# A change to a kernel

A Trainium2 kernel in raw Bass. Each change is traced through the code before it is run; then its result is given, and at the end why.

## The inputs

From the reference program:

~~~python
D_MODEL = 1024
BATCH = 1
SEQ = 256
DEPTH = 2
CTX_LEN = 256
GRID_W = 64
N_MOD = 9
D_FF = 2816
NORM_EPS = 1e-6
RWKV_HEAD = 64
D_RWKV = 3 * D_MODEL // 4
RWKV_HEADS = D_RWKV // RWKV_HEAD
DECAY_RANK = 64
ICLR_RANK = 64
GATE_RANK = 128
DECAY_SCALE = 0.606531
GN_EPS = 64e-5
D_FOURIER = D_MODEL // 4
FOURIER_GROUPS = 4
FOURIER_GROUP = D_FOURIER // FOURIER_GROUPS
D_A_IN = 3 * D_RWKV + DECAY_RANK + ICLR_RANK + GATE_RANK
D_EVEN_IN = D_A_IN + D_FOURIER
D_MIX_EVEN = D_RWKV + D_FOURIER
D_CONV = 3 * D_MODEL // 4
CONV_WIDTH = 31
POOL_WIDTHS = (2, 4, 8, 16)
D_POOL = D_MODEL // 4
POOL_GROUP = D_POOL // len(POOL_WIDTHS)
D_ODD_IN = 2 * D_CONV + D_POOL
D_MIX_ODD = D_CONV + D_POOL
DN_ALPHA = (2.0 * DEPTH) ** 0.25
DN_BETA = (8.0 * DEPTH) ** -0.25
LN_EPS = 1e-5
RG_WIDTH = D_MODEL
RG_BLOCKS = 16
RG_BLOCK = RG_WIDTH // RG_BLOCKS
CONV_W = 4
RG_C = 8.0
GLA_HEADS = 4
GLA_DK = (D_MODEL // 2) // GLA_HEADS
GLA_DV = D_MODEL // GLA_HEADS
GLA_RANK = 16
MLA_V = 128
def setup_inputs(seed=0):
    out = dict(first_inputs(seed))
    for name, value in second_inputs(seed + 1).items():
        if name != "x":
            out[name + "_2"] = value
    return out
def setup_inputs(seed=0):
    import zlib
    import numpy as np
    out = dict(_drawn_inputs(seed))
    spreads = {}
    factors = {'ctx': 3.627,
     'c_ctx': 5.616,
     'e_k_k': 6.907,
     'e_gn_w': 6.038,
     'e_gn_b': 8.0,
     'o_conv_b': 8.0,
     'o_cnorm_g': 4.989,
     'o_pool_scale': 3.985,
     'mod_b_2': 4.684,
     'conv_b_2': 8.0,
     'rg_ba_2': 31.733,
     'rg_bx_2': 8.0,
     'gla_wa2_2': 3.402,
     'gla_ba_2': 8.0,
     'gla_norm_g_2': 8.0,
     'q_norm_g_2': 8.0,
     'kv_norm_g_2': 8.0}
    for name, (base, spread) in spreads.items():
        noise = np.random.default_rng([zlib.crc32(name.encode()), seed]).standard_normal(out[name].shape)
        drawn = base * np.exp(spread * noise) if base else spread * noise
        out[name] = __import__('jax').numpy.asarray(drawn.astype(out[name].dtype))
    for name, factor in factors.items():
        out[name] = (out[name] * factor).astype(out[name].dtype)
    return out
~~~

## The kernel

This version passes the check below. Parts that the changes do not touch are left out, as marked.

~~~python
from contextlib import ExitStack
import numpy as np
import concourse.bass as bass
from concourse import mybir
ALU = mybir.AluOpType
ACT = mybir.ActivationFunctionType
AX = mybir.AxisListType
F32 = mybir.dt.float32
I32 = mybir.dt.int32
P = 128
D = 1024
DT = D // P
S = 256
# ... lines 14 to 18 left out
PRE = 4
# ... lines 20 to 23 left out
HD = 64
# ... lines 25 to 44 left out
    parts, at, n = [], {}, 0
    def add(name, a):
        nonlocal n
        full = np.zeros((P, a.shape[1]), np.float32)
        full[:a.shape[0]] = a
        parts.append(full)
        at[name] = (n, a.shape[1])
        n += a.shape[1]
# ... lines 53 to 75 left out
        both = np.concatenate([pick(u) for u in up], 1)
# ... lines 77 to 101 left out
        for of in names:
# ... lines 103 to 107 left out
        self.eng, self.sem, self.n = eng, sem, 0
# ... lines 109 to 115 left out
def build(nc, t, out, table_at, stop=None):
    stop = STOP if stop is None else stop
    with ExitStack() as ctx:
        def sb(name, shape, dt=F32):
            return ctx.enter_context(nc.sbuf_tensor(name, shape, dt))
        def sem(name):
            return ctx.enter_context(nc.semaphore(name))
# ... lines 123 to 132 left out
        SIL = sb("SIL", [P, 2, 2 * S])
        RS = sb("RS", [P, 2 * S])
# ... lines 135 to 138 left out
        PSF = ctx.enter_context(nc.psum_tensor("PS", [P, 8 * 512], F32))
        PS = [PSF[:, 512 * i:512 * (i + 1)] for i in range(8)]
# ... lines 141 to 154 left out
        def vec(name, i, n=1):
            a = VEC_AT[name] + i
            return VEC[:, a:a + n]
# ... lines 158 to 169 left out
        s_w = [sem(f"weights_loaded{i}") for i in range(2)]
        s_mm = sem("dense_tile_done")
        s_ev = sem("dense_tile_read")
# ... lines 173 to 176 left out
        s_xr = sem("x_ready")
# ... lines 178 to 182 left out
        count = {"w": 0, "t": PRE, "silu": 0}
        def ffn(gu, down, T, groups, mod, k, scale):
            tiles = 2 if T == S else 4
            sec = dict(kind="ffn", gu=gu.rearrange("(k p) n -> p k n", p=P), down=down.rearrange("(k p) n -> p k n", p=P),
                       T=T, groups=groups, w0=count["w"], t0=count["t"], silu0=count["silu"], per=tiles, mod=mod, k=k,
                       scale=scale)
# ... lines 189 to 216 left out
        def wide(c, kt, cols=2 * P):
            return wslot(c)[:, 0:kt * cols].rearrange("p (k n) -> p k n", k=kt)
# ... lines 219 to 241 left out
        YO = X[:, 1, 0:RT]
# ... lines 243 to 268 left out
        def bank(t, s, g=0):
# ... lines 270 to 345 left out
        def rwkv_ups(sp, t1):
            sp.wait_ge(s_mm, t1)
            sp.dma_start(WUP[0:HD], t["e_w_up"][0].rearrange("d r n -> r d n")).then_inc(s_mix, 16)
            sp.dma_start(WUP[HD:P], t["e_a_up"][0].rearrange("d r n -> r d n")).then_inc(s_mix, 16)
        def proj_pe(pe, mm, sec, rhs):
            idx = sec["t0"]
            for j, (src, tiles) in enumerate(sec["chunks"]):
                c = sec["w0"] + j
                pe.wait_ge(s_w[c % 2], 32 * (c // 2 + 1))
                kt, n_ = src.shape[1], src.shape[2]
                for q in tiles:
                    pe.wait_ge(s_ev, idx - 3)
                    x = rhs(idx - sec["t0"])
                    m_ = min(P, n_ - q * P)
                    for k in range(kt):
                        last = mm(PS[idx % 4][0:m_, 0:S], wide(c, kt, n_)[:, k, q * P:q * P + m_], x(k),
                                  start=(k == 0), stop=(k == kt - 1))
                    last.then_inc(s_mm, 1)
                    idx += 1
# ... lines 365 to 489 left out
        def rwkv_pe(pe, mm, ph):
# ... lines 491 to 515 left out
            for r in range(3):
                if r:
                    pe.wait_ge(s_pa if r == 1 else s_post, 1)
                for g in range(3):
                    pe.wait_ge(s_ev, idx - 3)
                    src = YO if r == 0 else PT1
# ... lines 522 to 545 left out
            pe.wait_ge(s_ev, m["pc"]["t0"])
            proj_pe(pe, mm, m["pc"], lambda i: lambda k: ZO[:, k])
        def rwkv_scan_act(act, A, seq):
# ... lines 549 to 574 left out
            for n in range(n0, n0 + CH):
# ... lines 576 to 594 left out
                for t in range(NT):
                    act.wait_ge(s_pp[t], e_pe.after(n, "KBT"))
                    A(part(KHT, t), flat(t, 1, 0), ACT.Copy)
                    A(part(BHT, t), flat(t, 1, 1), ACT.Copy, scale=-1.0).then_inc(s_va[t], 1)
                for t in range(NT):
                    act.wait_ge(s_pp[t], e_pe.after(n, "VT"))
                    A(part(VT1, t), flat(t, 1, 0), ACT.Copy)
                    vt = flat(t, 1, 0).rearrange("p (q f e) -> p q f e", q=TQ, f=2)
                    for f in range(2):
                        for g in range(2):
                            ins = A(cols4(VT0)[half(g), qs(t), f], vt[half(f), :, g], ACT.Copy)
# ... lines 606 to 618 left out
        def rwkv_act(act, A, link, ph):
            m = mixers["rwkv"]
            nsh = 0
            for seq in range(2):
                sec = m["pa" if seq == 0 else "pb"]
                n_tiles = sec["t1"] - sec["t0"]
                for i in range(n_tiles):
                    idx = sec["t0"] + i
                    act.wait_ge(s_mm, idx + 1)
                    if seq == 1 and i >= 20:
                        A(U_[:, i - 20], PS[idx % 4][:, 0:S], ACT.Copy).then_inc(s_ev, 1)
# ... lines 630 to 632 left out
                    A(ZP[:, nsh % 2, 1:S + 1], PS[idx % 4][:, 0:S], ACT.Copy).then_inc(s_ev, 1)
# ... lines 634 to 636 left out
                for d in range(2):
                    for q in range(RT):
# ... lines 639 to 642 left out
                        A(SG[:, i % 2], PS[idx % 4][:, 0:S], ACT.Sigmoid, bias=vec("e_w0", RT * d + q))\
                            .then_inc(s_ev, 1)
                        act.wait_ge(s_mm, idx + 2)
                        A(KA[d][:, q], PS[(idx + 1) % 4][:, 0:S], ACT.Sigmoid, bias=vec("e_a0", RT * d + q))\
# ... lines 647 to 661 left out
            for g in range(3):
                act.wait_ge(s_mm, idx + 1)
                ins = A(PT2[:, 2 * g:2 * g + 2], PS[idx % 4][:, :].rearrange("p (a b) -> p a b", a=2), ACT.Sqrt,
                        bias=eps["gn"], scale=1.0 / HD)
                ins.then_inc(s_ev, 1)
                idx += 1
            A(GD, GD, ACT.Sigmoid).then_inc(s_pa, 1)
            idx = m["post"] + 12
            for tt in range(2):
                act.wait_ge(s_mm, idx + 1)
                A(F1[:, tt], PS[idx % 4][:, :].rearrange("p (a b) -> p a b", a=2), ACT.Copy).then_inc(s_ev, 1)
                idx += 1
        def rwkv_scan_dve(dve, V, seq):
            lat = seq == 1
            eye = tab("eye64")
            def mask(name):
                return tab(name).rearrange("p (d e) -> p d e", d=2).unsqueeze(1).to_broadcast([P, TQ, 2, HD])
            def out(dst, t, s):
                return V.tensor_copy(cols4(dst)[:, qs(t)], outs(t, s))
            def out_and_eye(dst, t, s):
                return V.tensor_tensor(cols4(dst)[:, qs(t)], outs(t, s),
                                       eye.unsqueeze(1).unsqueeze(1).to_broadcast([P, TQ, 2, HD]), ALU.add)
# ... lines 684 to 700 left out
            for n in range(n0, n0 + CH):
                more = n + 1 < n0 + CH
                for t in range(NT):
# ... lines 704 to 706 left out
                    V.tensor_tensor(cols4(N2I)[:, qs(t)], cols4(N2)[:, qs(t)],
                                    eye.unsqueeze(1).unsqueeze(1).to_broadcast([P, TQ, 2, HD]), ALU.add)\
# ... lines 709 to 747 left out
                for t in range(NT):
# ... lines 749 to 754 left out
                    V.tensor_tensor(cols4(MST)[:, qs(t)], cols4(MST)[:, qs(t)],
                                    WC[:, n % 2, qs(t)].unsqueeze(3).to_broadcast([P, TQ, 2, HD]), ALU.mult)\
# ... lines 757 to 763 left out
        def rwkv_scan_pool(pool, seq):
            lat = seq == 1
            G = nc.gpsimd
            def chunk(n, d):
                c = n % CH if d == 0 else CH - 1 - n % CH
                return slice(c * HD, (c + 1) * HD)
# ... lines 770 to 785 left out
            def with_eye(t, n):
                pool.wait_ge(s_vf[t], e_masked.after(n, "MD"))
                G.tensor_tensor(cols4(IMD)[:, qs(t)], cols4(MD)[:, qs(t)],
                                tab("eye64").unsqueeze(1).unsqueeze(1).to_broadcast([P, TQ, 2, HD]), ALU.add)\
# ... lines 790 to 796 left out
            for n in range(n0, n0 + CH):
# ... lines 798 to 803 left out
                for name, of, to in (("ETR", ETR, ETI), ("ET2", ET2, ET2I)):
                    for t in range(NT):
                        pool.wait_ge(s_vd[t], e_dve.after(n, name))
                        G.tensor_tensor(cols4(to)[:, qs(t)], cols4(of)[:, qs(t)],
                                        tab("eye64").unsqueeze(1).unsqueeze(1).to_broadcast([P, TQ, 2, HD]), ALU.add)\
# ... lines 809 to 816 left out
        def rwkv_dve(dve, V, link, ph):
            m = mixers["rwkv"]
            DS = 0.606531
            link(V.tensor_scalar(MU[:, 0], vec("e_mu", 0, 20), -1.0, 1.0, ALU.mult, ALU.add))
            link(V.tensor_scalar(MU[:, 1], vec("e_mu", 0, 20), 0.5, None, ALU.mult))
            link(V.tensor_scalar(OKA[:, :], vec("e_k_a", 0, RT), -1.0, 1.0, ALU.mult, ALU.add))
# ... lines 823 to 828 left out
            for seq in range(2):
                sec = m["pa" if seq == 0 else "pb"]
                kinds = list(range(6, 19)) if seq == 0 else list(range(20))
                for i, f in enumerate(kinds):
                    idx = sec["t0"] + i
# ... lines 834 to 843 left out
                for d in range(2):
                    for q in range(RT):
# ... lines 846 to 851 left out
                        else:
                            link(V.tensor_scalar(P65[:, :, 1:HD + 1], ts4, -DS, None, ALU.mult))
                            V.tensor_tensor(Q_[1][:, q], P65[:, :, HD:HD + 1].to_broadcast([P, 4, HD + 1]), P65,
# ... lines 855 to 858 left out
                for d in range(2):
                    for q in range(RT):
                        ins = V.tensor_scalar(KD[d][:, q], KA[d][:, q], vec("e_k_a", q), OKA[:, q:q + 1], ALU.mult,
# ... lines 862 to 864 left out
                for q in range(RT):
                    ins = V.tensor_scalar(K_[:, q], K_[:, q], vec("e_k_k", q), None, ALU.mult)
# ... lines 867 to 893 left out
            for q in range(RT):
                ins = V.tensor_scalar(YO[:, q], YO[:, q], vec("e_gn_w", q), vec("e_gn_b", q), ALU.mult, ALU.add)
# ... lines 896 to 898 left out
            for q in range(RT):
                ins = V.tensor_scalar(PT1[:, q], PT1[:, q], vec("e_r_k", q), None, ALU.mult)
# ... lines 901 to 903 left out
                dve.wait_ge(s_mm, idx + 1)
                pv = PS[idx % 4][:, :].rearrange("p (a b) -> p a b", a=2)
                V.tensor_tensor(PT2[:, 2 * g:2 * g + 2], V_[:, 2 * g:2 * g + 2], pv, ALU.mult).then_inc(s_ev, 1)
                idx += 1
            dve.wait_ge(s_ev, idx)
            link(V.tensor_tensor(YO, YO, PT2, ALU.add))
            for g in range(3):
                dve.wait_ge(s_mm, idx + 1)
                pv = PS[idx % 4][:, :].rearrange("p (a b) -> p a b", a=2)
                V.tensor_tensor(ZO[:, 2 * g:2 * g + 2], YO[:, 2 * g:2 * g + 2], pv, ALU.mult).then_inc(s_ev, 1)
                idx += 1
            idx += 2
            dve.wait_ge(s_mm, idx + 1)
            V.tensor_copy(ZO[:, 6:8], PS[idx % 4][:, :].rearrange("p (a b) -> p a b", a=2)).then_inc(s_ev, 1)
            idx += 1
            dve.wait_ge(s_ev, idx)
            proj_add(dve, V, m["pc"])
        def proj_add(dve, V, sec):
            for i in range(DT):
                idx = sec["t0"] + i
                dve.wait_ge(s_mm, idx + 1)
                V.scalar_tensor_tensor(X[:, 0, i], PS[idx % 4][:, 0:S], HG[:, 0, i:i + 1], X[:, 0, i], ALU.mult,
                                       ALU.add).then_inc(s_ev, 1)
            dve.wait_ge(s_ev, sec["t1"])
        CW, CT_ = 31, 6
        UP = region(0, [CT_, S + CW - 1])
        CO = region(1716, [CT_, S])
        ZC = region(3328, [DT, S])
        PQ = region(5376, [2, S])
        POOLW = region(5888, [2, HD])
# ... lines 934 to 945 stand in the diff
            def cols(a):
# ... lines 947 to 955 stand in the diff
            def first(sp):
                sp.wait_ge(s_ev, m["pin"]["t0"])
                for g in range(4):
                    sp.dma_start(POOLW[(g % 2) * HD:(g % 2 + 1) * HD, g // 2], t["o_pool_w"][0, g]).then_inc(s_cw, 16)
                a, n_ = table_at["pool"]
                sp.dma_start(POOLM.rearrange("p a b c -> p (a b c)"), t["table"][:, a:a + n_]).then_inc(s_cw, 16)
            m["pin"]["first"] = first
            m["phases"] = conv_phases
# ... lines 964 to 1083 stand in the diff
        XAP = region(4096, [DT, S + 3])
        TH = region(4096, [DT, S])
        ST = region(4096, [4, 3, S])
        XC = region(6168, [DT, S])
        AR_ = region(8216, [DT, S])
        AI = region(10264, [DT, S])
        QG = region(12312, [4, S])
        KG = region(13336, [4, S])
        LA = region(14360, [4, S])
        YH = Y[:, :, S:2 * S]
        VTOK = X[:, 1].rearrange("p a b -> p (a b)").rearrange("p (t n) -> p t n", t=2)
        AF = ADAW[:, :, :, :].rearrange("p a b c -> p (a b c)")
        def spare(first, *shape):
            a = AF[:, first:first + int(np.prod(shape))]
            names = "abcd"[:len(shape)]
            return a.rearrange(f"p ({' '.join(names)}) -> p {' '.join(names)}", **dict(zip(names, shape)))
        RGW = spare(0, 2, DT, HD)
        WA2 = spare(1024, 512)
        QD, KI, KE = spare(1536, 4, S), spare(2560, 4, S), spare(3584, 4, S)
        KET = spare(4608, 2, 512)
        ZA = spare(5632, S)
        BC, DX = spare(6144, 4, S), spare(7168, 4, S)
        SCO = spare(7168, 4, 4, HD)
        RR = region(12312, [4, S])
        SPL = sb("SPL", [P, 5, DT])
        DEC = sb("DEC", [P, 4, 4])
        s_gw = sem("gla_weights_loaded")
        s_ga = sem("gla_scalar_step")
        def gla_plan():
            w = t["even_w_in_2"][0].rearrange("(k p) n -> p k n", p=P)
            def cols(a, n_=2 * P):
# ... lines 1115 to 1118 left out
            m["la"] = count["t"]
            m["rg"] = m["la"] + 4
            count["t"] = m["rg"] + 16
            m["pv"] = proj([(cols(3072 + 256 * j), pair) for j in range(4)])
            m["p2"] = proj([(cols(4096 + 256 * j), pair) for j in range(4)] + [(cols(1024 + 256 * j), pair) for j in range(4)])
            m["sc"] = count["t"]
            m["sq"] = m["sc"] + 1 + 2 + 8 + 8
            count["t"] = m["sq"] + 2
            wo = t["even_w_out_2"][0].rearrange("(k p) n -> p k n", p=P)
            m["pout"] = proj([(wo[:, :, 256 * j:256 * (j + 1)], pair) for j in range(4)])
            m["t1"] = count["t"]
            def first(sp):
                sp.wait_ge(s_acc, len(ADA_GROUPS))
                for g, name in enumerate(("rg_wa_2", "rg_wx_2")):
                    src = t[name][0].rearrange("(f b) i j -> b i f j", b=2)
                    for b in range(2):
                        sp.dma_start(RGW[b * HD:(b + 1) * HD, g], src[b]).then_inc(s_gw, 16)
# ... lines 1136 to 1139 left out
        def gla_phases(layer):
            m = mixers["gla"]
            n_y = n["y"]
            n_sp, n_xc, n_sp2, n_l, n_den, n_th, n_ls, n_be, n_qk = [bump("x") for _ in range(9)]
            n_pack, n_o = bump("x"), bump("x")
            e_done, ln_done, squared = 1, 2, 14
            def pe(pe, mm):
                pe.wait_ge(s_y, n_y)
                proj_pe(pe, mm, m["p1"], lambda i: lambda k: Y[:, k, 0:S])
# ... lines 1149 to 1156 left out
                pe.wait_ge(s_xr, n_xc)
                for f in range(DT):
                    for g in range(2):
                        pe.wait_ge(s_ev, idx - 3)
                        for b in range(2):
                            h = slice(b * HD, (b + 1) * HD)
# ... lines 1163 to 1166 left out
                idx = sec["t0"]
                for j in range(4):
                    c = sec["w0"] + j
                    pe.wait_ge(s_w[c % 2], 32 * (c // 2 + 1))
                    for tt in range(2):
                        pe.wait_ge(s_ev, idx - 3)
                        for k in range(DT):
                            last = mm(PS[idx % 4][:, 0:S], Y[:, k, tt * P:(tt + 1) * P], wide(c, DT)[:, k, :],
# ... lines 1175 to 1177 left out
                proj_pe(pe, mm, m["p2"], lambda i: lambda k: Y[:, k, 0:S])
                idx = m["sc"]
                pe.wait_ge(s_ev, idx)
                pe.wait_ge(s_xr, n_qk)
                for h in range(4):
                    for c in range(4):
                        tok = slice(c * HD, (c + 1) * HD)
# ... lines 1185 to 1189 left out
                for tt in range(2):
                    for h in range(4):
                        last = nc.tensor.transpose(PS[idx % 4][:, h * P:(h + 1) * P], KE[:, h, tt * P:(tt + 1) * P],
# ... lines 1193 to 1196 left out
                for h in range(4):
                    for par in range(2):
                        pe.wait_ge(s_ev, idx - 3)
                        r = slice(par * HD, (par + 1) * HD)
                        for tt in range(2 - par):
                            last = mm(PS[idx % 4][:, tt * S:(tt + 1) * S], KET[r, tt, h * P:(h + 1) * P],
                                      VTOK[r, tt, h * S:(h + 1) * S], start=True, stop=True)
# ... lines 1204 to 1206 left out
                for h in range(4):
                    for q in range(2):
                        pe.wait_ge(s_ev, idx - 3)
                        v = slice(h * S + q * P, h * S + (q + 1) * P)
# ... lines 1211 to 1228 left out
                pe.wait_ge(s_xr, n_o)
                proj_pe(pe, mm, m["pout"], lambda i: lambda k: Z16[:, k])
            def act(act, A, link):
                act.wait_ge(s_xr, n_sp)
                A(SPL[:, 1], SPL[:, 0], ACT.Exp, scale=-1.0).then_inc(s_ga, 1)
                act.wait_ge(s_ga, e_done)
                A(SPL[:, 2], SPL[:, 1], ACT.Ln, bias=eps["one"]).then_inc(s_ga, 1)
                idx = m["p1"]["t0"]
                for i in range(17):
                    act.wait_ge(s_mm, idx + 1)
                    b = PS[idx % 4][:, 0:S]
                    if i < 8:
                        A(XAP[:, i, 3:S + 3], b, ACT.Copy).then_inc(s_ev, 1)
                    elif i == 8:
                        A(ZA[0:16], b[0:16], ACT.Copy).then_inc(s_ev, 1)
                    elif i < 13:
                        A(QG[:, i - 9], b, ACT.Copy, scale=P ** -0.5).then_inc(s_ev, 1)
                    else:
                        A(KG[:, i - 13], b, ACT.Copy).then_inc(s_ev, 1)
                    idx += 1
                for h in range(4):
                    act.wait_ge(s_mm, idx + 1)
                    A(LA[:, h], PS[idx % 4][:, 0:S], ACT.Identity, bias=vec("gla_ba_2", h)).then_inc(s_ev, 1)
                    idx += 1
                for f in range(DT):
                    for g, (dst, name) in enumerate(((AR_, "rg_ba_2"), (AI, "rg_bx_2"))):
                        act.wait_ge(s_mm, idx + 1)
                        A(dst[:, f], PS[idx % 4][:, 0:S], ACT.Sigmoid, bias=vec(name, f)).then_inc(s_ev, 1)
                        idx += 1
                for i in range(24):
                    act.wait_ge(s_mm, idx + 1)
                    b = PS[idx % 4][:, 0:S]
                    if i < 8:
                        j, tt = i // 2, i % 2
                        A(VTOK[:, tt, j * S:(j + 1) * S], b, ACT.Copy).then_inc(s_ev, 1)
                    elif i < 16:
                        A(Z16[:, i], b, ACT.Silu).then_inc(s_ev, 1)
# ... lines 1266 to 1268 left out
                    if i == 0:
# ... lines 1270 to 1272 left out
                        A(DX, DX, ACT.Exp, scale=-1.0).then_inc(s_ga, 1)
                        act.wait_ge(s_ga, 4)
                        A(DX, DX, ACT.Ln, bias=eps["one"]).then_inc(s_ga, 1)
                    elif i == 2:
                        act.wait_ge(s_xr, n_l)
                        A(TH, AR_, ACT.Tanh, scale=-1.0).then_inc(s_ga, 1)
                        act.wait_ge(s_ga, 6)
                        A(AR_, AR_, ACT.Exp).then_inc(s_ga, 1)
                    elif i == 6:
                        act.wait_ge(s_xr, n_th)
                        A(TH, TH, ACT.Sqrt).then_inc(s_ga, 1)
                    elif i == 7:
                        act.wait_ge(s_xr, n_be)
                        A(QD, BC, ACT.Exp)
                        A(KI, BC, ACT.Exp, scale=-1.0)
# ... lines 1288 to 1290 left out
                act.wait_ge(s_ev, m["sq"])
                A(AI, AR_, ACT.Square).then_inc(s_ga, squared - 10)
                idx = m["sq"]
                for g in range(2):
                    act.wait_ge(s_mm, idx + 1)
                    A(RR[:, 2 * g:2 * g + 2], PS[idx % 4][:, :].rearrange("p (a b) -> p a b", a=2), ACT.Sqrt,
                      bias=eps["rms2"], scale=1.0 / S).then_inc(s_ev, 1)
                    idx += 1
            def dve(dve, V, link):
                def say(ins, k):
                    ins.then_inc(s_xr, 1)
                    dve.wait_ge(s_xr, k)
                lam = vec("rg_lam_2", 0, DT)
# ... lines 1304 to 1314 left out
                dve.wait_ge(s_ev, m["p1"]["t0"] + 8)
                for f in range(DT):
                    ins = V.tensor_scalar(XC[:, f], XAP[:, f, 0:S], vec("conv_w_2", f), vec("conv_b_2", f), ALU.mult,
                                          ALU.add)
                for k in range(1, 4):
                    link(ins)
                    for f in range(DT):
                        ins = V.scalar_tensor_tensor(XC[:, f], XAP[:, f, k:k + S], vec("conv_w_2", DT * k + f), XC[:, f],
# ... lines 1323 to 1340 left out
                for h in range(4):
                    bc = BC[:, h].rearrange("p (c e) -> p c e", c=4)
                    ins = V.tensor_tensor(DX[:, h].rearrange("p (c e) -> p c e", c=4),
                                          bc[:, :, HD - 1:HD].to_broadcast([P, 4, HD]), bc, ALU.subtract)
# ... lines 1345 to 1360 left out
                sv = SCO.rearrange("p h (c two) e -> p h c two e", two=2)
                for par in range(2):
                    r = slice(par * HD, (par + 1) * HD)
                    for h in range(4):
                        ins = V.scalar_tensor_tensor(sv[r, h, :, par], pv[r, h], 3.0e38,
                                                     tab("incl")[r, 0:HD].unsqueeze(1).to_broadcast([HD, 2, HD]), ALU.min,
# ... lines 1367 to 1369 left out
                for tt in range(2):
                    dve.wait_ge(s_mm, idx + 1)
                    V.tensor_copy(KET[:, tt], PS[idx % 4][:, :]).then_inc(s_ev, 1)
# ... lines 1373 to 1386 left out
                dve.wait_ge(s_ev, m["sq"] + 2)
# ... lines 1388 to 1392 left out
                for i in range(DT):
                    ins = V.scalar_tensor_tensor(Z16[:, 8 + i], AR_[:, i], vec("gla_norm_g_2", i % 2), Z16[:, 8 + i],
                                                 ALU.mult, ALU.mult)
                say(ins, n_o)
                proj_add(dve, V, m["pout"])
# ... lines 1398 to 1422 left out
        def mla_plan():
            w = t["odd_w_in_2"][0].rearrange("(k p) n -> p k n", p=P)
            m = dict(p1=proj([(w[:, :, 0:256], [0, 1]), (w[:, :, 256:448], [0, 1])]))
            m["nrm"] = count["t"]
            count["t"] += 2
            m["up"] = proj([(t["w_q_up_2"][0].rearrange("(k p) n -> p k n", p=P), list(range(16))),
                            (t["w_kv_up_2"][0].rearrange("(k p) n -> p k n", p=P), list(range(12)))])
            m["rot"] = count["t"]
            m["att"] = m["rot"] + 5
            count["t"] = m["att"] + 3 * NH
            wo = t["odd_w_out_2"][0].rearrange("(k p) n -> p k n", p=P)
            m["pout"] = proj([(wo[:, :, 256 * j:256 * (j + 1)], [0, 1]) for j in range(4)])
            m["t1"] = count["t"]
            def first(sp):
                sp.dma_start(POSI[:, :], t["positions_2"][0:1, :].to_broadcast([HD, S])).then_inc(s_pos, 16)
# ... lines 1438 to 1440 left out
        def mla_phases(layer):
            m = mixers["mla"]
            n_y = n["y"]
            n_ang, n_lat, n_rope = [bump("x") for _ in range(3)]
            def pe(pe, mm):
# ... lines 1446 to 1455 left out
                pe.wait_ge(s_xr, n_lat)
                sec = m["up"]
                c = sec["w0"]
                pe.wait_ge(s_w[c % 2], 32 * (c // 2 + 1))
# ... lines 1460 to 1471 left out
                pe.wait_ge(s_w[c % 2], 32 * (c // 2 + 1))
# ... lines 1473 to 1492 left out
                pe.wait_ge(s_xr, n_rope)
# ... lines 1494 to 1524 left out
                pe.wait_ge(s_ev, m["pout"]["t0"])
                proj_pe(pe, mm, m["pout"], lambda i: lambda k: ZM[:, k])
            def act(act, A, link):
                idx = m["p1"]["t0"]
                for i in range(4):
                    act.wait_ge(s_mm, idx + 1)
                    if i < 3:
                        A(CQ[:, i], PS[idx % 4][:, 0:S], ACT.Copy).then_inc(s_ev, 1)
                    else:
                        A(KP[0:HD], PS[idx % 4][0:HD, 0:S], ACT.Copy).then_inc(s_ev, 1)
# ... lines 1535 to 1542 left out
                for i in range(16):
                    act.wait_ge(s_mm, idx + 1)
                    if i < 8:
                        A(QN[:, i], PS[idx % 4][:, 0:S], ACT.Copy, scale=192 ** -0.5).then_inc(s_ev, 1)
                    else:
                        A(QP[0:HD, i - 8], PS[idx % 4][0:HD, 0:S], ACT.Copy, scale=192 ** -0.5).then_inc(s_ev, 1)
                    idx += 1
                for i in range(12):
                    act.wait_ge(s_mm, idx + 1)
                    if i < 8:
                        A(KN[:, i], PS[idx % 4][:, 0:S], ACT.Copy).then_inc(s_ev, 1)
# ... lines 1554 to 1558 left out
                act.wait_ge(s_xr, n_ang)
# ... lines 1560 to 1568 left out
            def dve(dve, V, link):
                def say(ins, k):
                    ins.then_inc(s_xr, 1)
                    dve.wait_ge(s_xr, k)
# ... lines 1573 to 1585 left out
                dve.wait_ge(s_ev, m["up"]["t0"])
# ... lines 1587 to 1593 left out
                for g in range(4):
                    dve.wait_ge(s_mm, idx + 1)
                    V.tensor_tensor(QR[h64, 2 * g:2 * g + 2], PS[idx % 4][h64, :].rearrange("p (a b) -> p a b", a=2),
                                    SIN[h64].unsqueeze(1).to_broadcast([HD, 2, S]), ALU.mult).then_inc(s_ev, 1)
# ... lines 1598 to 1653 left out
        for sec in F:
# ... lines 1655 to 1659 left out
        def add(kind, *args):
            phases.append((kind, *args))
        def bump(name):
            n[name] += PIECES if name == "y" else 1
            return n[name]
        def sum_squares(T, scale, e, centred=False):
# ... lines 1666 to 1685 left out
        def deepnorm(at, then):
            add("xsum", [x_waits(k + 1) for k in range(DT)], n["rs"], bump("ns"))
# ... lines 1688 to 1735 left out
        def _(sp):
# ... lines 1737 to 1743 left out
            def load_gu(sec, j, u):
                c = sec["w0"] + u
                for g in range(2):
                    sp.dma_start(gate_up(c)[:, g], sec["gu"][:, :, bass.ds(j * (2 * P) + g * FF, 2 * P)])\
                      .then_inc(s_w[c % 2], 16)
            def load_down(sec, j, u):
                c = sec["w0"] + PAIRS + u
                for g in range(2):
                    ks = slice(g * PAIRS, (g + 1) * PAIRS)
                    sp.dma_start(wide(c, FT)[:, ks], sec["down"][:, ks, bass.ds(j * (2 * P), 2 * P)])\
                      .then_inc(s_w[c % 2], 16)
            for sec in plan:
# ... lines 1756 to 1771 left out
                else:
                    if "first" in sec:
                        sec["first"](sp)
                    for j, (src, tiles) in enumerate(sec["chunks"]):
# ... lines 1776 to 1781 left out
                        for ks, cs in halves:
                            sp.dma_start(wide(c, kt, n)[:, ks, cs], src[:, ks, cs]).then_inc(s_w[c % 2], 16)
                    if "then" in sec:
                        sec["then"](sp)
            for i in range(PIECES):
                ks = slice(DT // PIECES * i, DT // PIECES * (i + 1))
                sp.wait_ge(s_xr, n_final - PIECES + 1 + i)
# ... lines 1789 to 1791 left out
        def _(pool):
            for g, (layer, tile) in enumerate(ADA_GROUPS):
                if g == 0:
                    pool.wait_ge(s_mm, PRE)
                if g == F[1]["group0"]:
# ... lines 1797 to 1802 left out
                    for i, name in enumerate(("c", "c_2")):
                        pool.dma_start(CB[:, i], t[name].to_broadcast([P, D])).then_inc(s_c2, 16)
# ... lines 1805 to 1809 left out
        def _(pe):
# ... lines 1811 to 1823 left out
            def ffn(sec, n_y):
                T, w0, t0, per = sec["T"], sec["w0"], sec["t0"], sec["per"]
                def unit(u, dyn):
                    c = w0 + u
                    n_w = 32 * (c // 2 + 1)
                    pe.wait_ge(s_w[c % 2], n_w if dyn is None else dyn * 16 + n_w)
# ... lines 1830 to 1847 left out
                pe.wait_ge(s_ev, t0 + per * PAIRS)
                td = t0 + per * PAIRS
                with steps(pe, 0, 4, 2) as j:
                    for u in range(2):
                        c = w0 + PAIRS + u
                        pe.wait_ge(s_w[c % 2], j * 16 + 32 * (c // 2 + 1))
# ... lines 1854 to 1895 left out
        def _(act):
            A = nc.scalar.activation
            link = Chain(act, s_act)
            def ffn(sec):
                T, t0, per, k0 = sec["T"], sec["t0"], sec["per"], sec["silu0"]
                def gate(f, u, dyn):
# ... lines 1902 to 1909 left out
                    A(SIL[:, u % 2, 0:T], PS[bank % 4][:, 0:T], ACT.Silu).then_inc(s_silu, 1)
# ... lines 1911 to 1915 left out
            def squares(src, dst, n_wait, kt=DT):
# ... lines 1917 to 1921 left out
            def root(T, scale, e, n, n_y, n_x):
# ... lines 1923 to 1925 left out
                if n_x:
                    act.wait_ge(s_xr, n_x)
                A(RS[:, 0:T], NORM_PS[:, 0:T], ACT.Sqrt, bias=eps[e], scale=scale).then_inc(s_rs, 1)
            act.dma_start(VEC[:, :], t["vectors"]).then_inc(s_vec, 16)
            act.dma_start(CT[:], t["table"][:, 0:ncols]).then_inc(s_tab, 16)
            for i, name in enumerate(("c", "c_ctx")):
                act.dma_start(CB[:, i], t[name].to_broadcast([P, D])).then_inc(s_cb, 16)
            act.wait_ge(s_vec, 16)
            A(SC[:, 0, :], vec("c", 0, DT), ACT.Silu)
            A(SC[:, 1, :], vec("c_ctx", 0, DT), ACT.Silu).then_inc(s_sc, 1)
            act.wait_ge(s_tab, 16)
            first = True
            for ph in phases:
                if ph[0] == "ffn":
                    if ph[1] == 1:
                        act.wait_ge(s_c2, 32)
                        A(CB[:, :], CB[:, :], ACT.Silu).then_inc(s_sc, 1)
# ... lines 1943 to 1945 left out
                elif ph[0] == "root":
                    root(*ph[1:])
                    if first:
                        act.wait_ge(s_cb, 32)
                        A(CB[:, :], CB[:, :], ACT.Silu).then_inc(s_sc, 1)
# ... lines 1951 to 1957 left out
        def _(dve):
# ... lines 1959 to 1997 left out
            def ffn(sec):
                T, t0, per, k0 = sec["T"], sec["t0"], sec["per"], sec["silu0"]
# ... lines 2000 to 2008 left out
                for u in range(PAIRS):
                    n_ = sec["groups"][u]
                    for q in range(2):
# ... lines 2012 to 2018 left out
                        V.tensor_tensor(H[:, f, 0:T], SIL[:, q, 0:T], up, ALU.mult).then_inc(s_ev, per // 2)
# ... lines 2020 to 2032 left out
                dve.wait_ge(s_ev, sec["t1"])
# ... lines 2034 to 2067 left out
            def scaled(n_rs, g, n_x):
# ... lines 2069 to 2073 left out
                ins.then_inc(s_xr, 1)
                dve.wait_ge(s_xr, n_x)
# ... lines 2076 to 2087 left out
            def center(n_ns, n_x):
# ... lines 2089 to 2091 left out
                for i in range(PIECES):
                    x = X[:, 0, kt * i:kt * (i + 1)]
                    V.tensor_tensor(x, x, RS[:, 0:S].unsqueeze(1).to_broadcast([P, kt, S]),
                                    ALU.subtract).then_inc(s_xr, 1)
                dve.wait_ge(s_xr, n_x)
            def layer_norm(n_rs, at, n_x, then, n_y):
# ... lines 2098 to 2102 left out
                for i in range(0, DT, kt):
# ... lines 2104 to 2108 left out
                    if not then:
                        ins.then_inc(s_xr, 1)
                    elif i + kt < DT:
                        link(ins)
                    else:
                        ins.then_inc(s_xr, 1)
                        dve.wait_ge(s_xr, n_x)
# ... lines 2116 to 2148 left out
    both = np.stack([np.asarray(inputs[name]).reshape(S, DT, P) for name in ("x", "ctx")])
# ... lines 2150 to 2164 left out
~~~

## The check

Each version is built for the chip and then run in the instruction-level simulator with its race detector on. The run must end, and the outputs must be finite and agree with the reference within bounds. A version can fail by a data race, a semaphore race, a deadlock, NaN or inf, wrong values, a read of memory that it has not written, or a refusal by the build. The simulator fills memory that was never written with NaN and refuses most reads of bytes that still belong to an earlier tile. The race detector takes semaphore waits and drains, with what follows from them, as order. Queue order serves between TensorE's matmuls and transposes, except in the row-tile case below; on another engine it does not order a compute instruction's write after an earlier compute instruction's read, whatever the distance. It also counts as data races, when nothing orders them, two engines on one PSUM bank and 32-partition quadrant, reads included; two matmuls from different row tiles of one tiling mode into one bank and quadrant; and two Pool instructions in which different Q7 cores both read or both write the same 16 partitions, the cores being counted from each operand's start partition. A wait on an engine's compute instruction covers its earlier compute instructions. Most reads of SBUF or PSUM bytes last written under another tensor's name are refused, padding included.

## Change 1, to the kernel above

~~~diff
--- before.py
+++ after.py
@@ -934,12 +934,19 @@
         QM = region(6016, [2, S])
         POOLM = region(6528, [4, 2, S])
         SQC = region(8704, [CT_, S])
-        VTAPS = 16
+        VTAPS = 20
+        PAD = CW // 2
+        CBANK = (0, 1, 2, 3, 4, 6)
         PTAPS = CW - VTAPS
         DIAG = region(10240, [3, PTAPS, P])
         s_dg = sem("tap_diagonals_ready")
         s_cw = sem("pool_tables_loaded")
-        s_sg = sem("gate_sigmoid_ready")
+        s_cu = sem("conv_input_ready")
+        s_tp = sem("taps_added")
+        s_cp = sem("tap_products_done")
+        s_ca = sem("taps_complete")
+        s_cq = sem("pool_product_done")
+        s_cr = sem("conv_normed")
         s_cz = sem("conv_branch_ready")
         def conv_plan():
             w = t["o_w_in"][0].rearrange("(k p) n -> p k n", p=P)
@@ -947,9 +954,6 @@
                 return w[:, :, a:a + 2 * P]
             m = dict(pin=proj([(cols(c), [0, 1]) for j in range(3) for c in (256 * j, 768 + 256 * j)]
                               + [(cols(1536), [0, 1])]))
-            m["cv"] = count["t"]
-            m["mid"] = m["cv"] + CT_
-            count["t"] = m["mid"] + 4 + 4
             wo = t["o_w_out"][0].rearrange("(k p) n -> p k n", p=P)
             m["pout"] = proj([(wo[:, :, 256 * j:256 * (j + 1)], [0, 1]) for j in range(4)])
             m["t1"] = count["t"]
@@ -964,120 +968,129 @@
             return m
         def conv_phases(layer):
             m = mixers["conv"]
-            sec, mid = m["pin"], m["mid"]
+            sec = m["pin"]
             n_y = n["y"]
             def pe1(pe, mm):
                 pe.wait_ge(s_y, n_y)
                 proj_pe(pe, mm, sec, lambda i: lambda k: Y[:, k, 0:S])
-                idx = m["cv"]
-                pe.wait_ge(s_ev, idx)
+                pe.wait_ge(s_ev, sec["t1"])
+                pe.wait_ge(s_cw, 80)
+                for tt in range(2):
+                    for g in range(4):
+                        h = slice((g % 2) * HD, (g % 2 + 1) * HD)
+                        o = (2 * tt + g // 2) * HD
+                        last = mm(PS[6 + g % 2][:, o:o + HD], PQ[h, g // 2, tt * P:(tt + 1) * P],
+                                  POOLW[h, g // 2], start=True, stop=True)
+                last.then_inc(s_cq, 1)
                 for f in range(CT_):
                     pe.wait_ge(s_dg, f + 1)
-                    if f >= 4:
-                        pe.wait_ge(s_ev, idx - 3)
+                    pe.wait_ge(s_cu, f + 1)
                     for k in range(PTAPS):
-                        last = mm(PS[idx % 4][:, 0:S], DIAG[:, f % 3, k], UP[:, f, VTAPS + k:VTAPS + k + S],
+                        last = mm(PS[CBANK[f]][:, 0:S], DIAG[:, f % 3, k], UP[:, f, VTAPS + k:VTAPS + k + S],
                                   start=(k == 0), stop=(k == PTAPS - 1))
-                    last.then_inc(s_mm, 1)
-                    idx += 1
+                    last.then_inc(s_cp, 1)
+                    if f == 0:
+                        pe.wait_ge(s_cz, 1)
+                        for g in range(4):
+                            h = slice((g % 2) * HD, (g % 2 + 1) * HD)
+                            for tt in range(2):
+                                last = mm(PS[5][h, (g // 2) * S:(g // 2 + 1) * S], QM[:, tt, g * HD:(g + 1) * HD],
+                                          POOLM[:, g, tt], start=(tt == 0), stop=(tt == 1))
+                        last.then_inc(s_cq, 1)
+                pe.wait_ge(s_cz, 2)
             def act1(act, A, link):
                 def diagonals(f):
                     if f >= 3:
-                        act.wait_ge(s_mm, m["cv"] + f - 2)
+                        act.wait_ge(s_cp, f - 2)
                     for k in range(PTAPS):
                         last = A(DIAG[:, f % 3, k], ident, ACT.Copy, scale=vec("o_conv_w", CT_ * (VTAPS + k) + f))
                     last.then_inc(s_dg, 1)
                 act.wait_ge(s_ev, sec["t0"])
                 for f in range(3):
                     diagonals(f)
-                for f in range(CT_):
-                    idx = sec["t0"] + 4 * (f // 2) + 2 + f % 2
-                    act.wait_ge(s_mm, idx + 1)
-                    if f >= 2:
-                        act.wait_ge(s_ev, idx - (5, 3)[f % 2])
-                    A(SIL[:, f % 2, 0:S], PS[idx % 4][:, 0:S], ACT.Sigmoid).then_inc(s_sg, 1)
-                for f in range(3, CT_):
+                for i in range(14):
+                    act.wait_ge(s_mm, sec["t0"] + i + 1)
+                    f = 2 * (i // 4) + i % 2
+                    ps = PS[(sec["t0"] + i) % 4][:, 0:S]
+                    if i >= 12:
+                        ins = A(PQ[:, i - 12], ps, ACT.Copy)
+                    elif i % 4 < 2:
+                        ins = A(UP[:, f, PAD:PAD + S], ps, ACT.Copy)
+                    else:
+                        ins = A(CO[:, f], ps, ACT.Sigmoid)
+                    ins.then_inc(s_ev, 1)
+                act.wait_ge(s_cq, 1)
+                for par in range(2):
+                    q = QM.rearrange("p t (g two c) -> p t g two c", g=2, two=2)
+                    ins = A(q[:, :, :, par], PS[6 + par][:, 0:S].rearrange("p (t g c) -> p t g c", t=2, g=2), ACT.Copy)
+                ins.then_inc(s_cz, 1)
+                diagonals(3)
+                act.wait_ge(s_cq, 2)
+                for g in range(2):
+                    ins = A(ZC[:, 6 + g], PS[5][:, g * S:(g + 1) * S], ACT.Copy, scale=vec("o_pool_scale", g))
+                ins.then_inc(s_cz, 1)
+                for f in range(4, CT_):
                     diagonals(f)
             def dve1(dve, V, link):
-                link(V.memset(UP, 0.0))
+                V.memset(UP[:, :, 0:PAD], 0.0)
+                link(V.memset(UP[:, :, PAD + S:S + 2 * PAD], 0.0))
+                n_tp = 0
+                for j in range(CT_ // 2):
+                    dve.wait_ge(s_ev, sec["t0"] + 4 * j + 4)
+                    for f in (2 * j, 2 * j + 1):
+                        u = UP[:, f, PAD:PAD + S]
+                        V.tensor_tensor(u, u, CO[:, f], ALU.mult).then_inc(s_cu, 1)
+                    for k in range(VTAPS):
+                        for f in (2 * j, 2 * j + 1):
+                            u, w = UP[:, f, k:k + S], vec("o_conv_w", CT_ * k + f)
+                            if k == 0:
+                                dve.wait_ge(s_cu, f + 1)
+                                ins = V.tensor_scalar(CO[:, f], u, w, vec("o_conv_b", f), ALU.mult, ALU.add)
+                            else:
+                                dve.wait_ge(s_tp, n_tp - 1)
+                                ins = V.scalar_tensor_tensor(CO[:, f], u, w, CO[:, f], ALU.mult, ALU.add)
+                            ins.then_inc(s_tp, 1)
+                            n_tp += 1
                 for f in range(CT_):
-                    idx = sec["t0"] + 4 * (f // 2) + f % 2
-                    dve.wait_ge(s_mm, idx + 1)
-                    dve.wait_ge(s_sg, f + 1)
-                    V.tensor_tensor(UP[:, f, CW // 2:CW // 2 + S], SIL[:, f % 2, 0:S], PS[idx % 4][:, 0:S], ALU.mult)\
-                        .then_inc(s_ev, 1 if f % 2 == 0 else 3)
-                for q in range(2):
-                    idx = sec["t0"] + 12 + q
-                    dve.wait_ge(s_mm, idx + 1)
-                    V.tensor_copy(PQ[:, q], PS[idx % 4][:, 0:S]).then_inc(s_ev, 1)
-                dve.wait_ge(s_ev, sec["t1"])
-                for f in range(CT_):
-                    ins = V.tensor_scalar(CO[:, f], UP[:, f, 0:S], vec("o_conv_w", f), vec("o_conv_b", f), ALU.mult,
-                                          ALU.add)
-                for k in range(1, VTAPS):
-                    link(ins)
-                    for f in range(CT_):
-                        ins = V.scalar_tensor_tensor(CO[:, f], UP[:, f, k:k + S], vec("o_conv_w", CT_ * k + f), CO[:, f],
-                                                     ALU.mult, ALU.add)
-                link(ins)
-                for f in range(CT_):
-                    dve.wait_ge(s_mm, m["cv"] + f + 1)
-                    V.tensor_tensor(CO[:, f], CO[:, f], PS[(m["cv"] + f) % 4][:, 0:S], ALU.add).then_inc(s_ev, 1)
-                dve.wait_ge(s_ev, m["mid"])
+                    dve.wait_ge(s_cp, f + 1)
+                    dve.wait_ge(s_tp, n_tp)
+                    V.tensor_tensor(CO[:, f], CO[:, f], PS[CBANK[f]][:, 0:S], ALU.add).then_inc(s_ca, 1)
+                dve.wait_ge(s_ca, CT_)
             add("do", pe1, act1, dve1)
-            add("squares", [CO], [SQC], [(s_ev, mid)])
-            add("sum", S, SQC, CT_, [bump("sq")], n["rs"])
+            for i in range(3):
+                two = slice(2 * i, 2 * i + 2)
+                add("squares", [CO[:, two]], [SQC[:, two]], [(s_ca, 2 * i + 2)])
+            add("sum", S, SQC, CT_, [bump("sq") for i in range(3)], n["rs"])
             add("root", S, 1.0 / 768, "rms", bump("ns"), n["y"], n["x"])
             n_rs = bump("rs")
-            n_u = bump("x")
             def pe2(pe, mm):
-                idx = mid
-                pe.wait_ge(s_cw, 80)
-                pe.wait_ge(s_ev, mid)
-                for tt in range(2):
-                    for par in range(2):
-                        pe.wait_ge(s_ev, idx - 3)
-                        h = slice(par * HD, (par + 1) * HD)
-                        for g2 in range(2):
-                            last = mm(PS[idx % 4][:, g2 * HD:(g2 + 1) * HD], PQ[h, g2, tt * P:(tt + 1) * P],
-                                      POOLW[h, g2], start=True, stop=True)
+                out = m["pout"]
+                idx = out["t0"]
+                for j, (src, tiles) in enumerate(out["chunks"]):
+                    c = out["w0"] + j
+                    pe.wait_ge(s_w[c % 2], 32 * (c // 2 + 1))
+                    for q in tiles:
+                        if idx - out["t0"] >= 4:
+                            pe.wait_ge(s_ev, idx - 3)
+                        for i, k in enumerate((6, 7, 0, 1, 2, 3, 4, 5)):
+                            if idx == out["t0"] and i >= 2 and i % 2 == 0:
+                                pe.wait_ge(s_cz, 2 + i // 2)
+                            last = mm(PS[idx % 4][:, 0:S], wide(c, DT)[:, k, q * P:(q + 1) * P], ZC[:, k],
+                                      start=(i == 0), stop=(i == DT - 1))
                         last.then_inc(s_mm, 1)
                         idx += 1
-                pe.wait_ge(s_ev, idx)
-                for g in range(4):
-                    pe.wait_ge(s_ev, idx - 3)
-                    h = slice((g % 2) * HD, (g % 2 + 1) * HD)
-                    for tt in range(2):
-                        last = mm(PS[idx % 4][h, 0:S], QM[:, tt, g * HD:(g + 1) * HD], POOLM[:, g, tt],
-                                  start=(tt == 0), stop=(tt == 1))
-                    last.then_inc(s_mm, 1)
-                    idx += 1
-                pe.wait_ge(s_ev, idx)
-                pe.wait_ge(s_cz, 1)
-                proj_pe(pe, mm, m["pout"], lambda i: lambda k: ZC[:, k])
             def act2(act, A, link):
-                act.wait_ge(s_xr, n_u)
-                for f in range(CT_):
-                    last = A(ZC[:, f], CO[:, f], ACT.Silu, scale=vec("o_cnorm_g", f))
-                last.then_inc(s_cz, 1)
+                for i in range(3):
+                    act.wait_ge(s_cr, i + 1)
+                    for f in (2 * i, 2 * i + 1):
+                        last = A(ZC[:, f], CO[:, f], ACT.Silu, scale=vec("o_cnorm_g", f))
+                    last.then_inc(s_cz, 1)
             def dve2(dve, V, link):
                 dve.wait_ge(s_rs, n_rs)
                 link(V.reciprocal(RS[:, 0:S], RS[:, 0:S]))
-                V.tensor_tensor(CO, CO, RS[:, 0:S].unsqueeze(1).to_broadcast([P, CT_, S]), ALU.mult).then_inc(s_xr, 1)
-                idx = mid
-                for tt in range(2):
-                    for par in range(2):
-                        dve.wait_ge(s_mm, idx + 1)
-                        q = QM[:, tt].rearrange("p (g two c) -> p g two c", g=2, two=2)
-                        V.tensor_copy(q[:, :, par], PS[idx % 4][:, 0:P].rearrange("p (g c) -> p g c", g=2))\
-                            .then_inc(s_ev, 1)
-                        idx += 1
-                for g in range(4):
-                    h = slice((g % 2) * HD, (g % 2 + 1) * HD)
-                    dve.wait_ge(s_mm, idx + 1)
-                    V.tensor_scalar(ZC[h, 6 + g // 2], PS[idx % 4][h, 0:S], vec("o_pool_scale", g // 2)[h], None,
-                                    ALU.mult).then_inc(s_ev, 1)
-                    idx += 1
+                for i in range(3):
+                    co = CO[:, 2 * i:2 * i + 2]
+                    V.tensor_tensor(co, co, RS[:, 0:S].unsqueeze(1).to_broadcast([P, 2, S]), ALU.mult).then_inc(s_cr, 1)
                 proj_add(dve, V, m["pout"])
             add("do", pe2, act2, dve2)
         Z16 = region(0, [16, S])
~~~

### Trace

1. Hunks in order.
 - Constants: VTAPS goes from 16 to 20, so PTAPS = 11; PAD = 15; CBANK = (0,1,2,3,4,6). `s_sg` goes; six semaphores arrive.
 - `conv_plan`: the `cv` and `mid` tile ranges go, so pout starts at pin's t1.
 - `pe1`: pool products into banks 6 and 7, tap products into CBANK, pooling into bank 5.
 - `act1`: evacuates all 14 pin tiles into UP, CO and PQ, then writes QM and ZC[6:8].
 - `dve1`: pad memsets, gate product in place, 20 taps with `s_tp`, then the bank adds with `s_ca`.
 - Squares in three pieces; `pe2`, `act2` and `dve2` re-gated by `s_cz` and `s_cr`; the `n_u` bump goes.

2. Regions. DIAG is 3*11*128 = 4224 from 10240, ending at 14464; it used to end at 16000. UP is 6*286 = 1716, exactly where CO starts. CO ends at 3252, before ZC at 3328. Nothing new overlaps.

3. The s_ev count. pin has 7 chunks of 2 tiles, so t1 = t0+14, and ACT now issues 14 single increments, i = 0..13. Previously the count was 6 pairs of 1+3 plus 2, hence 26? Correction: each pair gives 1+3 = 4 for four tiles, three pairs give 12, plus 2 makes 14. The totals agree. With `cv` and `mid` gone from both s_mm and s_ev, pout t0 = t1, and `proj_add` continues from there.

4. Tile mapping. Chunks run (256j, 768+256j). i=0,1 are the UP side for f=0,1; i=2,3 are gates for f=0,1; i=6 gives f=2*1+0=2, a gate; i=11 gives f=5, a gate; 12 and 13 go to PQ. DVE waits t0+4j+4, i.e. t0+4, t0+8, t0+12, so both operands of the pair have landed.

5. Do ACT's new writes into UP, CO and PQ meet earlier users of the region? ACT first waits `s_ev, sec["t0"]` and then s_mm of a pin tile, which PE issues only after `s_y, n_y`. The memsets cover columns 0:15 and 271:286; ACT writes 15:271. Bytes are disjoint and all 286 columns get written. PE's view of the pads follows from `link` and then s_cu.

6. DVE hazards. `V.tensor_tensor(u, u, CO[:, f], ALU.mult)` raises s_cu to f+1. Tap 0 waits that value before overwriting CO[f] and reading u. For k=1, f=0: n_tp=2 waits 1, the completion of instruction 0, which wrote the same CO[f]. Middle, j=1, k=1: n_tp=42 waits 41, instruction 40. Last, n_tp=119 waits 118, instruction 117, the same f at k=18. The final adds wait 120. Each read of CO is covered.

7. Deadlock? ACT makes diagonals 0..2, evacuates, and waits s_cq 1. PE reaches that after s_ev t1 and s_cw 80; `first` issues five DMAs of 16, which is 80. PE f=0 needs s_dg 1 and s_cu 1, neither dependent on PE's later work. PE then waits s_cz 1, raised by ACT before `diagonals(3)`, which needs s_cp 1, already issued. f=3 needs s_dg 4; f=4 needs diagonals(4), which needs s_cp 2; f=5 needs s_cp 3. PE's closing wait for s_cz 2 follows s_cq 2. No cycle.

8. Row tiles. Pool products use K=64 at start partitions 0 and 64. `PS[6 + g % 2]` sends the lower row tile to bank 6 and the upper to bank 7. The Trainium skill's PSUM page warns that different row tiles may not write one bank at once; here each has its own. Offsets o are 0, 64, 128, 192, and ACT's `(t g c)` view reads them in that order into QM's `(g two c)` slot par. Shapes are [128, 2, 2, 64] on both sides.

9. Bank 5. g=0 writes partitions 0:64, columns 0:256; g=2 writes the same quadrants, columns 256:512. The start of g=2 clears bits over the bank, as that PSUM page says, but not data, and g=0 has already had its stop. g=1 and g=3 use the other quadrants. ACT reads after s_cq 2 with scale column g over all 128 partitions, the same channels as the removed per-half form.

10. Tap banks. Banks 0-3 were last read by ACT, closed by PE's `s_ev, sec["t1"]`. Bank 6 for f=5 follows PE's s_cz 1, after ACT's reads of 6 and 7. DVE reads bank f after s_cp f+1, while PE is in another bank; its f=5 read of bank 6 inherits the s_cz wait through PE.

11. Squares and sum. Three calls wait s_ca 2, 4, 6 and three sq bumps match them. Sum's body, and the bank of NORM_PS, are left out. Could sum write its bank while DVE still reads bank 4 (s_ca 5) or 6 (s_ca 6)? Sum may begin once s_ca is 2. The question turns on NORM_PS; no printed line places it in bank 4 or 6, so no conflict is shown. Banks 5 and 7, if one of them is meant, are closed by s_cz 2 at the end of `pe1`.

12. pout's first four tiles have no s_ev wait and overwrite banks 0-3. DVE's adds there are done: sum takes all three sq values, the last of which needs s_ca 6. ZC[6], ZC[7] are covered by s_cz 2; i=2, 4, 6 wait 3, 4, 5, matching k=0, 2, 4 and `act2`'s three increments. From the fifth tile the wait is idx-3, as in `proj_pe`.

13. `dve2`: the reciprocal is linked; CO is scaled after s_rs, hence after the squares read it; s_cr rises 1..3. The s_xr increment and its bump leave together, so later x counts stay matched. ACT and DVE operands are fp32 in legal memories.

14. Weighing: nothing printed fails. The riskiest access is the pout write into banks 0-3 without an s_ev wait, closed by the sum's sq waits over `(s_ca, 2 * i + 2)`. The residual doubt is the hidden bank of NORM_PS. The forecast is that the version passes.

Verdict before the run: it passes the check (chance of passing: 80 in 100).

### Result

The version passed the check. It also gave the right result on a Trainium2 chip.

## Why change 1 passed

A near version failed with a data race:

~~~text
PsumBankConflict: PSUM bank conflict (core 0): PE WRITE(PS) and the earlier PE WRITE(PS) both use PSUM bank 7, partitions 0-31, and nothing orders them: the earlier instruction is PE instruction #6946 and engine PE is only synchronized with PE instructions through #6945. PSUM collision: two Tensor Engine matmuls from different row tiles (stationary operands at SBUF partitions 0 and 64, tiling mode 64x128) write the same PSUM bank quadrant (partitions 0-127 and 0-127) without ordering. The PE array runs different row tiles of one tiling mode concurrently; on trn2 this is NRT error 1004 (PSUM_COLLISION) at 4 or more fp32 columns per matmul and silently wrong sums at 1-2 columns.
[cut]
~~~

From that version to this one:

~~~diff
--- before.py
+++ after.py
@@ -979,5 +979,6 @@
                     for g in range(4):
                         h = slice((g % 2) * HD, (g % 2 + 1) * HD)
-                        last = mm(PS[7][:, tt * S + g * HD:tt * S + (g + 1) * HD], PQ[h, g // 2, tt * P:(tt + 1) * P],
+                        o = (2 * tt + g // 2) * HD
+                        last = mm(PS[6 + g % 2][:, o:o + HD], PQ[h, g // 2, tt * P:(tt + 1) * P],
                                   POOLW[h, g // 2], start=True, stop=True)
                 last.then_inc(s_cq, 1)
@@ -1020,5 +1021,8 @@
                     ins.then_inc(s_ev, 1)
                 act.wait_ge(s_cq, 1)
-                A(QM.rearrange("p t n -> p (t n)"), PS[7][:, :], ACT.Copy).then_inc(s_cz, 1)
+                for par in range(2):
+                    q = QM.rearrange("p t (g two c) -> p t g two c", g=2, two=2)
+                    ins = A(q[:, :, :, par], PS[6 + par][:, 0:S].rearrange("p (t g c) -> p t g c", t=2, g=2), ACT.Copy)
+                ins.then_inc(s_cz, 1)
                 diagonals(3)
                 act.wait_ge(s_cq, 2)
~~~

The place most likely to break is the pool product in `pe1`. Its operands `PQ[h, g // 2, ...]` and `POOLW[h, g // 2]` cover 64 partitions starting at 0 for even g and at 64 for odd g, so consecutive matmuls run on different row tiles, and each writes all 128 output partitions. The PSUM and TensorE tiling rule on the skill page says different row tiles may not access one bank at the same time; TensorE queue order does not serve there.

`PS[6 + g % 2][:, o:o + HD]` gives row tile 0 bank 6 and row tile 64 bank 7, so no two row tiles share a bank. The near version wrote every g into `PS[7][:, tt * S + g * HD:...]`; its message names bank 7, stationary operands at partitions 0 and 64, tiling mode 64x128. Those are the lines that differ.

The split is carried through on the reading side: `o = (2 * tt + g // 2) * HD` gives 0, 64, 128, 192 in each bank, and ACT reads both banks after `act.wait_ge(s_cq, 1)`, scattering by `par` into QM's `(g two c)` order. The later tap product in bank 6 (f=5) comes after PE's `pe.wait_ge(s_cz, 1)`.

The trace in hindsight. Step 8 decided it: it found the two row tiles, cited the rule and showed the banks apart; the near run confirms that this was the real risk. Step 14 misplaces the risk: it calls the pout write into banks 0-3 the riskiest access, where the near version failed at the pool product of step 8. Step 2's 4224 and 14464, step 3's 14, and step 6's 41 and 118 recount correctly; step 3 corrects its own 26. Step 11 rests on left-out lines for NORM_PS and for the body of sum; the pass settles that no conflict arises there. Steps 11 to 13 also lean on the unseen squares and sum code for the order of the squares before s_rs; the pass bears that out. The chip gave the right result as well.

To carry over. When matmuls of one tiling mode with stationary operands at partitions 0 and 64 write the same 32-partition quadrants and are issued back to back with no wait or drain between, check that each row tile has its own PSUM bank, and that the reader undoes the split.
